# A change to a kernel

A Trainium2 kernel in raw Bass. Each change is traced through the code before it is run; then its result is given, and at the end why.

## The inputs

From the reference program:

~~~python
D_MODEL = 1024
BATCH = 1
SEQ = 512
DEPTH = 1
CHUNK = 64
N_META = 16
BLOCK = math.gcd(N_META, CHUNK)
N_MIXERS = 2
N_LAYERS_A = (DEPTH + N_MIXERS - 1) // N_MIXERS
N_LAYERS_B = DEPTH // N_MIXERS
EPS = 1e-6
D_FF = 2816
A_HEADS = 8
A_DK = D_MODEL // 2 // A_HEADS
A_DV = D_MODEL // A_HEADS
A_CONV = 4
A_QK = A_HEADS * A_DK
A_V = A_HEADS * A_DV
A_COLS = 2 * A_QK + 2 * A_V + 2 * A_HEADS
B_HEADS = 8
B_DK = 128
B_DV = D_MODEL // B_HEADS
B_F = B_HEADS * B_DK
B_I = B_HEADS * B_DV
B_COLS = 2 * B_F + 2 * B_I
MLA_HEADS = 8
Q_LORA_RANK = 256
KV_LORA_RANK = 128
QK_NOPE_DIM = 64
QK_ROPE_DIM = 32
V_HEAD_DIM = 64
MLA_SCALE = (QK_NOPE_DIM + QK_ROPE_DIM) ** -0.5
Q_BLOCK = 128
RET_HEADS = 8
RET_HEAD_DIM = 64
RET_CHUNK = 128
D_MIX = MLA_HEADS * V_HEAD_DIM + RET_HEADS * RET_HEAD_DIM
ROPE_THETA = 10000.0
D_IN = sum(IN_SIZES)
SPLIT_POINTS = tuple(int(s) for s in np.cumsum(IN_SIZES)[:-1])
_drawn_inputs = setup_inputs
def setup_inputs(seed=0):
    out = dict(first_inputs(seed))
    for name, value in second_inputs(seed + 1).items():
        if name != "x":
            out[name + "_2"] = value
    return out
def setup_inputs(seed=0):
    import zlib
    import numpy as np
    out = dict(_drawn_inputs(seed))
    spreads = {}
    factors = {'a_conv_b': 3.867,
     'ffn1_norm_2': 8.0,
     'mix_norm_2': 5.395,
     'q_norm_2': 8.0,
     'kv_norm_2': 8.0,
     'ffn2_norm_2': 23.261}
    for name, (base, spread) in spreads.items():
        noise = np.random.default_rng([zlib.crc32(name.encode()), seed]).standard_normal(out[name].shape)
        drawn = base * np.exp(spread * noise) if base else spread * noise
        out[name] = __import__('jax').numpy.asarray(drawn.astype(out[name].dtype))
    for name, factor in factors.items():
        out[name] = (out[name] * factor).astype(out[name].dtype)
    return out
~~~

## The kernel

This version passes the check below. Parts that the changes do not touch are left out, as marked.

~~~python
from contextlib import ExitStack
import numpy as np
import concourse.bass as bass
from concourse import mybir
F32 = mybir.dt.float32
F32R = mybir.dt.float32r
I32 = mybir.dt.int32
ACT = mybir.ActivationFunctionType
ALU = mybir.AluOpType
AX_X = mybir.AxisListType.X
P = 128
D = 1024
KD = D // P
META = 16
SEQ = 512
TOK = META + SEQ
HALF = TOK // 2
DFF = 2816
KF = DFF // P
EPS = 1e-6
CH = SEQ // P
HEADS = 8
A_DK = 64
A_QK = HEADS * A_DK
A_V = D
CONV = 4
Q_RANK, KV_RANK, ROPE_DIM, NOPE, V_DIM = 256, 128, 32, 64, 64
QK_DIM = NOPE + ROPE_DIM
MLA_SCALE = QK_DIM ** -0.5
RET_DIM = 64
RET = HEADS * RET_DIM
ROPE_THETA = 10000.0
WIN = SEQ + SEQ - P
SLOTS = 4
UNIT = 1024
STARTED = 1
AHEAD = SLOTS - 1
# ... lines 38 to 52 left out
NCONST = _n
# ... lines 54 to 78 left out
def program(nc, dram, out, stop=99):
    ctx = ExitStack()
    def sb(name, shape, dt=F32):
        return ctx.enter_context(nc.sbuf_tensor(name, shape, dt))
    def region(tensors):
        with ExitStack() as r:
            return {n: r.enter_context(nc.sbuf_tensor(n, s, dt)) for n, s, dt in tensors}
# ... lines 86 to 89 left out
    def sems(stage, names):
        return {n: ctx.enter_context(nc.semaphore(f"{stage}_{n}")) for n in names}
    hT = sb("hT", [P, KD * TOK])
    raw = sb("raw", [P, SLOTS, UNIT])
    whi = sb("whi", [P, SLOTS, UNIT], F32R)
    wlo = sb("wlo", [P, SLOTS, UNIT], F32R)
    wa = sb("wa", [P, 2 * TOK])
    wb = sb("wb", [P, 2 * TOK])
    sq = sb("sq", [P, 2 * TOK])
    acc = sb("acc", [P, TOK])
    rbc = sb("rbc", [P, TOK])
# ... lines 101 to 142 left out
    ps = ctx.enter_context(nc.psum_tensor("ps", [P, 8, 512], F32))
    def cols(n):
        return (0, TOK) if n == TOK else (META, SEQ)
    def tile(buf, k, n, start=0):
        o, w = cols(n)
        ap = buf[:, bass.ds(k * TOK + o, w)]
        return ap.rearrange("p (a n) -> p a n", a=2) if n == TOK else ap
    def bank(b, n, rows=P):
        return ps[0:rows, b:b + 2, 0:HALF] if n == TOK else ps[0:rows, b, :]
    def pieces(b, n):
        if n == TOK:
            return [(ps[:, b + c, 0:HALF], HALF * c, HALF) for c in range(2)]
        return [(ps[:, b, :], META, SEQ)]
    def gain(name, k):
        return vec[:, VEC[name] + k:VEC[name] + k + 1]
    def kcols(w, c0, n, k0=0, kn=KD):
        return w[k0 * P:(k0 + kn) * P, c0:c0 + n].rearrange("(k p) n -> p k n", p=P)
    FFN_PIECES = [(0, 8), (8, 8), (16, KF - 16)]
    NU_UP, NU_DOWN = 2 * KF, KD * len(FFN_PIECES)
    NU_FFN = NU_UP + NU_DOWN
    w1, w2 = dram["a_w_in"][0], dram["w_in_2"][0]
    VCOL = 2 * A_QK
    OCOL = VCOL + A_V
    GCOL = OCOL + A_V
    units1 = [kcols(w1, m * P, P) for m in range(8)] + [kcols(w1, GCOL, 2 * HEADS)]
    units1 += [kcols(w1, VCOL + 512 * n, 512, 2 * j, 2) for n in range(2) for j in range(4)]
    units1 += [kcols(w1, OCOL + m * P, P) for m in range(8)]
    units1 += [kcols(dram["a_w_out"][0], m * P, P) for m in range(8)]
    c_kv, c_kpe = Q_RANK, Q_RANK + KV_RANK
    c_rq = c_kpe + ROPE_DIM
    c_rk, c_rv, c_rg = c_rq + RET, c_rq + 2 * RET, c_rq + 3 * RET
    units2 = [kcols(w2, m * P, P) for m in range(2)] + [kcols(w2, c_kv, P), kcols(w2, c_kpe, ROPE_DIM)]
    units2 += [kcols(w2, c + m * P, P) for c in (c_rq, c_rk) for m in range(4)]
    units2 += [kcols(w2, c_rv, 512, 2 * j, 2) for j in range(4)]
    units2 += [kcols(w2, c_rg + m * P, P) for m in range(4)]
    units2 += [kcols(dram["w_uq_2"][0], 384 * j, 384, 0, 2) for j in range(2)]
    units2 += [kcols(dram["w_ukv_2"][0], 0, 1024, 0, 1)]
    units2 += [kcols(dram["w_o_2"][0], m * P, P) for m in range(8)]
    f_in, f_out = dram["ffn_w_in"][0], dram["ffn_w_out"][0]
    FFNS = [
# ... lines 183 to 189 left out
    U_M1 = NU_FFN
# ... lines 191 to 197 left out
    raw_loaded = [ctx.enter_context(nc.semaphore(f"raw_loaded{s}")) for s in range(SLOTS)]
    hi_done, lo_done, unit_done = (ctx.enter_context(nc.semaphore(n)) for n in ("hi_done", "lo_done", "unit_done"))
    def slot_view(buf, u, a, n):
        return buf[:, u % SLOTS, 0:a * n].rearrange("p (a n) -> p a n", a=a)
    init = sems("init", ["x0", "x1", "x2", "x3", "meta", "ident", "gains", "vecs", "const", "turned", "h_ready", "eps"])
    NORM = ["sq_ready", "summed", "hi_ready", "x_ready"]
    OUTP = ["v_ready", "sq_ready", "acc_done"]
    norm_s, out_s = sems("norm", NORM), sems("out", OUTP)
    res_s = sems("res", ["t_ready", "h_ready"])
    ffn_s = sems("ffn", ["gate_scaled", "silu_done", "banks_free", "product", "hi_ready", "hid_ready"])
    r_s = sems("rms", ["sums", "root", "recip", "spread", "ready"])
    norm_at = [dict(sq_ready=KD * i, summed=i, hi_ready=KD * i, x_ready=KD * i) for i in range(6)]
    out_at = [dict(v_ready=(KD + 2) * i, sq_ready=KD * i, acc_done=(KD + 2) * i) for i in range(6)]
    res_at = [dict(t_ready=KD * i, h_ready=KD * i) for i in range(3)]
    ffn_at = [dict(gate_scaled=KF * i, silu_done=KF * i, banks_free=(KF + 2) * i, product=KF * i, hi_ready=KF * i,
                   hid_ready=(KF + 2) * i) for i in range(4)]
    N0, R0, N1, R1, N2, R2, N3, N4, N5, N6 = range(10)
    R_TOK = {N0: TOK, R0: TOK, N1: TOK}
    r_at = [dict(sums=i, root=i, recip=i, spread=i,
                 ready=sum(2 if j in R_TOK else 1 for j in range(i))) for i in range(10)]
    a1 = sems("mlstm", ["const", "z_ready", "conv_done", "qk_ready", "pad", "gates_read", "neg_abs", "softplus",
                        "nm_ready", "em_ready", "v_ready", "v_split", "qk_hi", "qk_split", "S_hi", "S_split", "og_raw", "og_ready", "a_turned", "acol_ready", "bc_done",
                        "E_ready", "dots", "S_ready", "num_done", "num_kept", "rden", "d_turned", "rb_done", "y_ready",
                        "y_hi", "y_split"])
    a2 = sems("mix2", ["const", "pos", "decay", "raw_ready", "swapped", "swap_used", "roped", "angle", "trig",
                       "csq", "cstat", "croot", "cnorm", "chi", "csplit", "rg_ready", "rv_ready", "lg1", "lg2", "lg_ready",
                       "arg", "dec_ready", "dots", "RS_ready", "o_done", "ob_ready", "mean", "cent", "csq2",
                       "var", "rroot", "r_ready", "r_hi", "r_split", "dec_used"])
    a3 = sems("mla", ["q_part", "cosine", "q_raw", "swapped", "q_ready", "k_part", "k_ready", "kpe_ready", "v_part",
                      "v_ready", "dots", "max_ready", "P_exp", "P_ready", "turned", "PT_act", "PT_dve",
                      "o_done", "o_hi", "o_split"])
    fin_s = sems("fin", ["t_ready", "turned", "kept_act", "stored"])
    steps = {e: ctx.enter_context(nc.semaphore(f"{e}_step")) for e in ("dve", "act")}
    step_count = {"dve": 0, "act": 0}
    def link(e, name, ins):
        step_count[name] += 1
        ins.then_inc(steps[name], 1)
        e.wait_ge(steps[name], step_count[name])
    def load_ffn(sp, f):
        u0 = f["u0"]
        first = 0
        if u0 == 0:
            for j in range(SLOTS):
                src = kcols(f["gate"] if j % 2 == 0 else f["up"], (f["gc"] if j % 2 == 0 else f["uc"]) + (j // 2) * P, P)
                sp.dma_start(slot_view(raw, j, KD, P), src).then_inc(raw_loaded[j], 16)
            first = 1
        with sp.Fori(first, KF // 2) as i:
            for j in range(4):
                u = u0 + j
                sp.wait_ge(lo_done, 4 * i + (u - SLOTS + 1))
                w, c = (f["gate"], f["gc"]) if j % 2 == 0 else (f["up"], f["uc"])
                src = w.rearrange("(k p) n -> p k n", p=P)[:, :, bass.ds(i * (2 * P) + (c + (j // 2) * P), P)]
                sp.dma_start(slot_view(raw, u, KD, P), src).then_inc(raw_loaded[u % SLOTS], 16)
        u0 += NU_UP
        with sp.Fori(0, 2) as i:
            for j in range(4):
                for q, (k0, kn) in enumerate(FFN_PIECES):
                    u = u0 + 3 * j + q
                    sp.wait_ge(lo_done, 12 * i + (u - SLOTS + 1))
                    src = f["down"][k0 * P:(k0 + kn) * P, :].rearrange("(k p) n -> p k n", p=P)
                    sp.dma_start(slot_view(raw, u, kn, P), src[:, :, bass.ds(i * (4 * P) + j * P, P)]) \
                      .then_inc(raw_loaded[u % SLOTS], 16)
    def load_units(sp, u0, units):
        for j, src in enumerate(units):
            u = u0 + j
            sp.wait_ge(lo_done, u - SLOTS + 1)
            sp.dma_start(slot_view(raw, u, src.shape[1], src.shape[2]), src).then_inc(raw_loaded[u % SLOTS], 16)
    def prog_sync(sp):
        for c in range(CH):
            sp.dma_start(x_tok[:, c, :], dram["x"][0, c * P:(c + 1) * P, :]).then_inc(init[f"x{c}"], 16)
        load_ffn(sp, FFNS[0])
        load_units(sp, U_M1, units1)
        load_ffn(sp, FFNS[1])
        load_ffn(sp, FFNS[2])
        load_units(sp, U_M2, units2)
        load_ffn(sp, FFNS[3])
        for c in range(CH):
            sp.wait_ge(fin_s["kept_act"], 2 * (c + 1))
            sp.dma_start(out[0, c * P:(c + 1) * P, :], fin["otok"][:, c, :]).then_inc(fin_s["stored"], 16)
        sp.wait_ge(fin_s["stored"], 16 * CH)
    def pool_lo(pool, u0, u1):
        def lo(u, r=0):
            pool.wait_ge(hi_done, SLOTS * r + (u + 1))
            pool.tensor_tensor(wlo[:, u % SLOTS, :], raw[:, u % SLOTS, :], whi[:, u % SLOTS, :].bitcast(F32),
                               ALU.subtract).then_inc(lo_done, 1)
        whole = (u1 - u0) // SLOTS
        if whole > 0:
            with pool.Fori(0, whole) as r:
                for j in range(SLOTS):
                    lo(u0 + j, r)
# ... lines 288 to 294 stand in the diff
        for h in range(HEADS):
            for q, (j, w) in enumerate(S_PARTS):
                e = e_tile(h, j, None, w)
                pool.wait_ge(a1["S_hi"], 3 * h + q + 1)
                pool.tensor_tensor(e_tile(h, j, m1r["E_r"], w), e, e_tile(h, j, Shi, w).bitcast(F32), ALU.subtract) \
                    .then_inc(a1["S_split"], 1)
# ... lines 301 to 304 left out
    def pool_rope(pool):
        rows = slice(NOPE, QK_DIM)
# ... lines 307 to 329 left out
        pool_lo(pool, U_M2 + 20 + AHEAD, UNITS)
    cursor = [0]
    def split_hi(act, u, reg=None, stride=0):
        s = u % SLOTS
        if reg is None:
            if u >= UNITS:
                return
            act.wait_ge(raw_loaded[s], 16 * (u // SLOTS + 1))
            if u >= SLOTS:
                act.wait_ge(unit_done, STARTED + u - SLOTS + 1)
        else:
            act.wait_ge(raw_loaded[s], reg * (16 * stride // SLOTS) + 16 * (u // SLOTS + 1))
            act.wait_ge(unit_done, STARTED + reg * stride + (u - SLOTS + 1))
        act.activation(whi[:, s, :], raw[:, s, :], ACT.Copy).then_inc(hi_done, 1)
    def split_to(act, last):
        while cursor[0] <= min(last + AHEAD, UNITS - 1):
            split_hi(act, cursor[0])
            cursor[0] += 1
    def act_root(act, i):
        at, n = r_at[i], R_TOK.get(i, SEQ)
        c0 = 0 if n == TOK else 1
        act.wait_ge(r_s["sums"], at["sums"] + 1)
        act.activation(rcol[:, c0:], ps[:, 7, c0:CH + 1], ACT.Sqrt, scale=1.0 / D, bias=eps[:, :]) \
           .then_inc(r_s["root"], 1)
# ... lines 354 to 359 stand in the diff
    def act_norm(act, i, n, source, offset, squares, name, g0):
        s, at = norm_s, norm_at[i]
        for k in range(KD):
            act.wait_ge(source, offset + k + 1)
            act.activation(tile(xhi, k, n), tile(hT, k, n), ACT.Copy, scale=gain(name, g0 + k)) \
               .then_inc(s["hi_ready"], 1)
            if squares:
                act.activation(tile(sqbuf, k, n), tile(hT, k, n), ACT.Square).then_inc(s["sq_ready"], 1)
    def act_ffn(act, i):
        f, s, at = FFNS[i], ffn_s, ffn_at[i]
        n, u0 = f["n"], f["u0"]
        def gated(r, b):
            act.wait_ge(s["gate_scaled"], at["gate_scaled"] + r * 2 + (b + 1))
            act.activation(tile(wa, b, n), tile(wa, b, n), ACT.Silu).then_inc(s["silu_done"], 1)
            act.wait_ge(s["product"], at["product"] + r * 2 + (b + 1))
# ... lines 375 to 380 left out
                for e in (2 * b + AHEAD, 2 * b + AHEAD + 1):
                    split_hi(act, u0 + e, r, 4)
                gated(r, b)
        cursor[0] += NU_UP - 4
    def act_out(act, i, n, add, u0, per):
# ... lines 386 to 392 stand in the diff
            else:
                act.wait_ge(unit_done, STARTED + d * per + (u0 + per * (j + 1)))
                value = out_bank(i, j % 4, n)
            act.activation(tile(sq, j % 2, n), value, ACT.Square).then_inc(s["sq_ready"], 1)
        if u0 + 8 * per >= UNITS:
# ... lines 398 to 407 left out
    def act_mlstm(act):
        s, u0 = a1, U_M1
        for m in range(8):
            split_to(act, u0 + m)
            if m >= 1:
                act.wait_ge(s["conv_done"], m)
                act.activation(m1["qkT"][:, (m - 1) * TOK:m * TOK], cacc((m - 1) % 2), ACT.Silu) \
                   .then_inc(s["qk_ready"], 1)
        act.wait_ge(s["conv_done"], 8)
        act.activation(m1["qkT"][:, 7 * TOK:8 * TOK], cacc(1), ACT.Silu).then_inc(s["qk_ready"], 1)
        split_to(act, u0 + 8)
        act.wait_ge(s["neg_abs"], 1)
        link(act, "act", act.activation(gc, gc, ACT.Exp))
        act.activation(gc, gc, ACT.Ln, bias=ones[0:HEADS, 0:1]).then_inc(s["softplus"], 1)
        for n in range(2):
            split_to(act, u0 + 9 + 4 * n + 3)
            act.wait_ge(unit_done, STARTED + u0 + 9 + 4 * n + 4)
            for c in V_ORDER:
                hi, _, bank_, r = v_part(n, c)
                act.activation(hi, bank_, ACT.Copy, scale=r).then_inc(s["v_ready"], 1)
# ... lines 428 to 433 left out
        act.wait_ge(s["const"], 32)
        act.activation(m1r["selcol_r"][:, :], m1["selcol"][:, :], ACT.Copy).then_inc(s["qk_hi"], 1)
        act.wait_ge(unit_done, STARTED + u0 + 25)
# ... lines 437 to 460 left out
    def act_mix2(act):
        s, u0 = a2, U_M2
# ... lines 463 to 465 left out
        for e in range(12):
            split_to(act, u0 + e)
            if e == 1:
                for k in range(2):
                    act.wait_ge(s["raw_ready"], k + 1)
                    act.activation(sq[:, k * TOK:k * TOK + SEQ], m2["cq"][:, k, :], ACT.Square).then_inc(s["csq"], 1)
            if e == 2:
                act.wait_ge(s["raw_ready"], 3)
                act.wait_ge(s["cstat"], 1)
                act.activation(sq[:, 0:SEQ], m2["ckv"][:, :], ACT.Square).then_inc(s["csq"], 1)
# ... lines 476 to 493 left out
        act.wait_ge(unit_done, STARTED + u0 + 16)
# ... lines 495 to 514 left out
        for h in range(2, HEADS + 1):
            m = h // 2 - 1
            if h % 2 == 0:
                act.wait_ge(s["o_done"], m + 1)
                act.activation(tile(wa, m % 2, SEQ), ps[:, m % 2, :], ACT.Copy).then_inc(s["ob_ready"], 1)
            if h + 1 < HEADS:
                decays(h + 1)
            if h % 2 == 0:
                act.wait_ge(s["cent"], m + 1)
                act.activation(tile(sq, m % 2, SEQ), tile(wa, m % 2, SEQ), ACT.Square).then_inc(s["csq2"], 1)
# ... lines 525 to 527 left out
    def act_deviation(act, m):
        act.wait_ge(a2["var"], m + 1)
        link(act, "act", act.activation(rbc[:, 0:SEQ], ps[:, 7, :], ACT.Ln, bias=eps[:, :]))
        act.activation(rbc[:, 0:SEQ], rbc[:, 0:SEQ], ACT.Exp, scale=-0.5).then_inc(a2["rroot"], 1)
    def act_ret_hi(act, m):
        act.wait_ge(a2["r_ready"], m + 1)
        act.activation(tile(xhi, 4 + m, SEQ), tile(wa, m % 2, SEQ), ACT.Copy).then_inc(a2["r_hi"], 1)
    def act_mla(act):
        s, u0 = a3, U_M2 + 20
        act.wait_ge(a2["dec_used"], CH * HEADS)
        for h in range(HEADS):
# ... lines 539 to 543 left out
            if h % 4 == 3:
                act.wait_ge(unit_done, STARTED + u0 + h // 4 + 1)
# ... lines 546 to 551 left out
        for c in range(CH):
            if c < CH - 1:
                act.wait_ge(s["v_part"], c + 1)
            else:
                act.wait_ge(unit_done, STARTED + u0 + 3)
            act.activation(m3["vm"][:, c, :], ps[:, 6 + c % 2, :], ACT.Copy).then_inc(s["v_ready"], 1)
# ... lines 558 to 588 left out
    def prog_scalar(act):
        act.dma_start(ident[:, :], dram["const"][:, CONST["ident"]]).then_inc(init["ident"], 16)
# ... lines 591 to 595 left out
        for name, n in VEC_ROWS:
            src = rows[name] if name in rows else dram[name].rearrange("a (k p) -> (a k) p", p=P)
            act.dma_start(vrows[VEC[name]:VEC[name] + n, :], src).then_inc(init["gains" if name == "norm_gains" else "vecs"], 16)
            if name == "norm_gains":
                act.dma_start(meta_tok[:, :], dram["meta_tokens"]).then_inc(init["meta"], 16)
        act.dma_start(ones[:, :], dram["const"][:, CONST["ones"]]).then_inc(init["const"], 16)
        act.dma_start(gateb[:, :], dram["a_gate_b"].rearrange("a (t h) -> h (a t)", t=2),
                      allow_slow_non_contiguous=True).then_inc(init["const"], 16)
# ... lines 604 to 613 left out
        for name in ("tri", "selcol"):
            act.dma_start(m1[name][:, :], dram["const"][:, CONST[name]]).then_inc(a1["const"], 16)
# ... lines 616 to 632 left out
        for name in ("permpe", "perm", "block", "invf", "relpos", "relneg"):
            act.dma_start(m2[name][:, :], dram["const"][:, CONST[name]]).then_inc(a2["const"], 16)
# ... lines 635 to 648 left out
        act.wait_ge(r_s["recip"], r_at[N6]["recip"] + 1)
# ... lines 650 to 665 left out
    def v_part(n, c):
        rows, j = (META, 0) if c < 0 else (P, c + 1)
        hi, lo = ((m1["vm_hi"], m1["vm_lo"]) if c < 0 else (m1["v_hi"][:, c], m1["v_lo"][:, c]))
        half = slice(n * 512, (n + 1) * 512)
        return hi[:, half], lo[:, half], ps[0:rows, V_BANK[n][c], :], rcol[0:rows, j:j + 1]
    ga, gb = wa[0:HEADS, 0:TOK], wa[0:HEADS, TOK:2 * TOK]
    gc, go = wb[0:HEADS, 0:TOK], wb[0:HEADS, TOK:2 * TOK]
    V_ORDER = [0, -1, 1, 2, 3]
    V_BANK = [{0: 0, 1: 1, 2: 2, 3: 3, -1: 4}, {0: 5, 1: 6, 2: 7, 3: 0, -1: 4}]
    QK_BANK = [4, 5, 6, 7, 2]
    def dve_rms(v, i):
        s, at, n = r_s, r_at[i], R_TOK.get(i, SEQ)
        c0 = 0 if n == TOK else 1
        v.wait_ge(s["root"], at["root"] + 1)
        v.reciprocal(rcol[:, c0:], rcol[:, c0:]).then_inc(s["recip"], 1)
    def r_ready(v, i):
        v.wait_ge(r_s["ready"], r_at[i]["ready"] + (2 if i in R_TOK else 1))
    def lo_of_x(v, i, k, n, name, g0):
        v.wait_ge(norm_s["hi_ready"], norm_at[i]["hi_ready"] + k + 1)
        v.scalar_tensor_tensor(out=tile(xlo, k, n), in0=tile(hT, k, n), scalar=gain(name, g0 + k),
                               in1=tile(xhi, k, n).bitcast(F32), op0=ALU.mult, op1=ALU.subtract) \
         .then_inc(norm_s["x_ready"], 1)
    def sum_square(v, i, k, n):
        def add(a, b, *needs):
# ... lines 690 to 694 left out
        if k % 2 == 1:
            v.wait_ge(norm_s["sq_ready"], norm_at[i]["sq_ready"] + k + 1)
# ... lines 697 to 707 left out
    def dve_ffn(v, i, rms):
        f, s, at, n, u0 = FFNS[i], ffn_s, ffn_at[i], FFNS[i]["n"], FFNS[i]["u0"]
        r_ready(v, rms)
        with v.Fori(0, KF // 2) as r:
            for b in range(2):
                v.wait_ge(unit_done, STARTED + r * 4 + (u0 + 2 * b + 1))
                v.wait_ge(s["banks_free"], at["banks_free"] + r * 2 + (b + 1))
                v.tensor_tensor(tile(wa, b, n), bank(2 * b if n == TOK else b, n), tile(rbc, 0, n), ALU.mult) \
                 .then_inc(s["gate_scaled"], 1)
                v.wait_ge(s["silu_done"], at["silu_done"] + r * 2 + (b + 1))
                v.wait_ge(unit_done, STARTED + r * 4 + (u0 + 2 * b + 2))
                v.wait_ge(s["hid_ready"], at["hid_ready"] + r * 2 + (b + 1))
                v.tensor_tensor(tile(wb, b, n), tile(wa, b, n), bank(4 + 2 * b if n == TOK else 2 + b, n), ALU.mult) \
                 .then_inc(s["banks_free"], 1)
                v.wait_ge(s["banks_free"], at["banks_free"] + r * 2 + (b + 3))
                v.tensor_tensor(tile(wb, b, n), tile(wb, b, n), tile(rbc, 0, n), ALU.mult).then_inc(s["product"], 1)
                v.wait_ge(s["hi_ready"], at["hi_ready"] + r * 2 + (b + 1))
                v.tensor_tensor(tile(hid_lo, r * 2 + b, n), tile(wb, b, n),
                                tile(hid_hi, r * 2 + b, n).bitcast(F32), ALU.subtract).then_inc(s["hid_ready"], 1)
    def free_ffn(v):
# ... lines 728 to 734 stand in the diff
        with v.Fori(0, 2) as r:
            for j in range(4):
                if add is not None:
                    v.wait_ge(unit_done, STARTED + r * (4 * per) + (u0 + per * (j + 1)))
# ... lines 739 to 757 stand in the diff
                v.tensor_tensor(tile(wa, k % 2, n), tile(value, k, n), tile(rbc, 0, n), ALU.mult).then_inc(s["t_ready"], 1)
            if k >= 2:
                lo_of_x(v, norm, k - 2, n, name, g0)
    def dve_mlstm(v):
        s, u0 = a1, U_M1
# ... lines 763 to 765 left out
        v.memset(go, 1.0).then_inc(s["pad"], 1)
        v.wait_ge(s["pad"], 1)
        r_ready(v, N1)
        for m in range(8):
            b = m % 2
            v.wait_ge(unit_done, STARTED + u0 + m + 1)
            if m >= 2:
                v.wait_ge(s["conv_done"], m - 1)
            v.tensor_tensor(zpad(b)[:, 3:3 + TOK].rearrange("p (a n) -> p a n", a=2), bank(2 * (m % 3), TOK),
                            tile(rbc, 0, TOK), ALU.mult).then_inc(s["z_ready"], 1)
            v.wait_ge(s["z_ready"], m + 1)
            if m >= 2:
                v.wait_ge(s["qk_ready"], m - 1)
            w = [gain("a_conv_w", 8 * j + m) for j in range(CONV)]
            link(v, "dve", v.tensor_scalar(cacc(b), zpad(b)[:, 3:3 + TOK], w[3], gain("a_conv_b", m), ALU.mult, ALU.add))
            for j in (2, 1):
                link(v, "dve", v.scalar_tensor_tensor(out=cacc(b), in0=zpad(b)[:, j:j + TOK], scalar=w[j], in1=cacc(b),
                                                      op0=ALU.mult, op1=ALU.add))
            v.scalar_tensor_tensor(out=cacc(b), in0=zpad(b)[:, 0:TOK], scalar=w[0], in1=cacc(b), op0=ALU.mult,
                                   op1=ALU.add).then_inc(s["conv_done"], 1)
        v.wait_ge(unit_done, STARTED + u0 + 9)
        g2 = [x.rearrange("p (a n) -> p a n", a=2) for x in (ga, gb)]
        rg2 = tile(rbc, 0, TOK)[0:HEADS]
        link(v, "dve", v.tensor_tensor(g2[0], bank(4, TOK, HEADS), rg2, ALU.mult))
        v.tensor_tensor(g2[1], bank(6, TOK, HEADS), rg2, ALU.mult).then_inc(s["gates_read"], 1)
        link(v, "dve", v.tensor_scalar(ga, ga, gateb[:, 0:1], None, ALU.add))
        v.wait_ge(s["gates_read"], 1)
        link(v, "dve", v.tensor_scalar(gb, gb, gateb[:, 1:2], None, ALU.add))
        v.scalar_tensor_tensor(out=gc, in0=gb, scalar=-1.0, in1=gb, op0=ALU.mult, op1=ALU.min).then_inc(s["neg_abs"], 1)
        v.wait_ge(s["softplus"], 1)
        link(v, "dve", v.scalar_tensor_tensor(out=gb, in0=gb, scalar=0.0, in1=gc, op0=ALU.min, op1=ALU.subtract))
        link(v, "dve", v.tensor_tensor_scan(gc, go, gb, 0.0, ALU.mult, ALU.add))
        link(v, "dve", v.tensor_tensor(ga, ga, gc, ALU.subtract))
        link(v, "dve", v.tensor_tensor_scan(gb, ga, ga, 0.0, ALU.max, ALU.max))
        link(v, "dve", v.tensor_tensor(gc, gc, gb, ALU.add))
# ... lines 801 to 803 left out
        for n in range(2):
            for q, c in enumerate(V_ORDER):
                hi, lo, bank_, r = v_part(n, c)
                v.wait_ge(s["v_ready"], 5 * n + q + 1)
# ... lines 808 to 813 left out
        for m in range(8):
            v.wait_ge(unit_done, STARTED + u0 + 17 + m + 1)
            v.tensor_tensor(tile(m1["y"], m, SEQ), ps[:, 1 + m % 2, :], rbc[:, META:TOK], ALU.mult).then_inc(s["og_raw"], 1)
# ... lines 817 to 827 left out
        v.wait_ge(a1["const"], 32)
# ... lines 829 to 871 left out
    def dve_normed(v, m):
        ob = tile(wa, m % 2, SEQ)
        v.wait_ge(a2["rroot"], m + 1)
        v.tensor_tensor(ob, ob, rbc[:, 0:SEQ], ALU.mult).then_inc(a2["r_ready"], 1)
# ... lines 876 to 881 left out
    def dve_mix2(v):
        s, u0 = a2, U_M2
# ... lines 884 to 887 left out
        v.wait_ge(s["const"], 96)
# ... lines 889 to 908 left out
        def rope(r):
# ... lines 910 to 919 left out
            v.tensor_tensor(x, x, tmp, ALU.add).then_inc(s["roped"], 1)
# ... lines 921 to 924 left out
        def leave(e):
            rows = ROPE_DIM if e == 3 else P
            v.wait_ge(unit_done, STARTED + u0 + at_unit[e] + 1)
            dst = raws[at_unit[e]]
            v.scalar_tensor_tensor(out=dst, in0=ps[0:rows, mix_bank(e), :], scalar=RET_DIM ** -0.5 if 8 <= e < 12 else 1.0,
                                   in1=rbc[0:rows, META:TOK], op0=ALU.mult, op1=ALU.mult).then_inc(s["raw_ready"], 1)
        def latents(step):
            if step == 0:
                v.wait_ge(s["croot"], 2)
                for k in range(3):
                    x = latent(k)[0]
                    r0 = 0 if k < 2 else TOK
                    v.scalar_tensor_tensor(out=x, in0=x, scalar=gain("q_norm_2", k) if k < 2 else gain("kv_norm_2", 0),
                                           in1=wb[:, r0:r0 + SEQ], op0=ALU.mult, op1=ALU.mult).then_inc(s["cnorm"], 1)
# ... lines 939 to 973 left out
        after = {}
# ... lines 975 to 993 left out
    def dve_mla(v):
        s, u0 = a3, U_M2 + 20
        rows = slice(NOPE, QK_DIM)
        for h in range(HEADS):
# ... lines 998 to 1001 left out
            link(v, "dve", v.tensor_tensor(tmp, m3["sinm"][rows, :], ps[rows, 2 + h % 2, :], ALU.mult))
            v.wait_ge(s["cosine"], h + 1)
            v.tensor_tensor(x, x, tmp, ALU.add).then_inc(s["q_ready"], 1)
            v.tensor_copy(m3["kT"][rows, h, :], m3["kpe"][rows, :]).then_inc(s["kpe_ready"], 1)
            if h == 1:
                dve_normed(v, 3)
            if h == 2:
                dve_ret_lo(v, 3)
        def maximum(h, c):
            g = CH * h + c
            v.wait_ge(s["dots"], g + 1)
            link(v, "dve", v.reduce_max(small[:, 24 + c:25 + c], ps[:, c % 2, :], AX_X))
            if h >= 1:
                v.wait_ge(s["P_exp"], g - CH + 1)
            v.tensor_scalar(small[:, c:c + 1], small[:, 24 + c:25 + c], -MLA_SCALE, None, ALU.mult) \
             .then_inc(s["max_ready"], 1)
        def scale(h, c):
            v.wait_ge(s["P_exp"], CH * h + c + 1)
            link(v, "dve", v.reciprocal(small[:, 16 + c:17 + c], small[:, 8 + c:9 + c]))
# ... lines 1021 to 1052 left out
    def prog_vector(v):
# ... lines 1054 to 1056 left out
        v.tensor_copy(vec[:, 0:NGAINS], ps[:, 5, 0:NGAINS]).then_inc(init["h_ready"], 1)
# ... lines 1058 to 1060 left out
        for k in range(KD):
            v.wait_ge(init["turned"], 3 + k)
            v.tensor_copy(hv[:, k, META:TOK], ps[:, k % 4, :]).then_inc(init["h_ready"], 1)
        v.wait_ge(init["turned"], KD + 3)
        v.tensor_copy(vec[:, NGAINS:], ps[:, 5, NGAINS:NVEC]).then_inc(init["h_ready"], 1)
# ... lines 1066 to 1070 left out
        dve_out(v, 0, TOK, ybuf, NU_UP, 3, gains=(8, 0.5))
# ... lines 1072 to 1084 left out
        free_out(v, 2, SEQ)
        dve_ffn(v, 1, N2)
        dve_out(v, 2, SEQ, ybuf, FFNS[1]["u0"] + NU_UP, 3, gains=(40, 0.5))
        dve_rms(v, R2)
        free_ffn(v)
        dve_res(v, 2, SEQ, ybuf, R2, 3, "ffn1_norm_2", 0)
        for k in range(1, KD):
            sum_square(v, 3, k, SEQ)
        dve_rms(v, N3)
        free_out(v, 3, SEQ)
        dve_ffn(v, 2, N3)
        dve_out(v, 3, SEQ, hT, FFNS[2]["u0"] + NU_UP, 3, add=0.5)
        dve_norm(v, 4, SEQ, "mix_norm_2", 0)
        dve_rms(v, N4)
        dve_mix2(v)
        free_out(v, 4, SEQ)
        dve_mla(v)
        dve_out(v, 4, SEQ, hT, U_M2 + 23, 1, add=1.0)
        free_ffn(v)
        dve_norm(v, 5, SEQ, "ffn2_norm_2", 0)
        dve_rms(v, N5)
        free_out(v, 5, SEQ)
        dve_ffn(v, 3, N5)
        dve_out(v, 5, SEQ, hT, FFNS[3]["u0"] + NU_UP, 3, add=0.5)
        for k in range(KD):
            v.tensor_scalar(fin["fin"][:, k, :], tile(hT, k, SEQ), gain("final_norm_2", k), None, ALU.mult) \
             .then_inc(fin_s["t_ready"], 1)
        dve_rms(v, N6)
    NORM_OF_FFN = [0, 2, 3, 5]
    def out_bank(i, j, n):
        return bank(2 * (j % 2) if n == TOK else j % 2 + (0 if i == 1 else 4), n)
    def product(pe, outs, lhs, rhs, first, last):
        n = 0
        for l, r in ((0, 0), (0, 1), (1, 0)):
            for o, x in zip(outs, rhs):
                ins = pe.matmul(o, lhs[l], x[r], start=first and n == 0, stop=last and n == 2)
            n += 1
        return ins
    def w_tile(u, k, n=P, c0=0, width=P):
        return [w[:, u % SLOTS, k * n + c0:k * n + c0 + width] for w in (whi, wlo)]
    def x_cols(k, o, w):
        return [x[:, k * TOK + o:k * TOK + o + w] for x in (xhi, xlo)]
    def project(pe, b, n, u, norm=None, width=P, wn=P):
        for k in range(KD):
            if norm is not None:
                pe.wait_ge(norm_s["x_ready"], norm_at[norm]["x_ready"] + k + 1)
            p = pieces(b, n)
            ins = product(pe, [o[0:width] for o, _, _ in p], w_tile(u, k, wn, 0, width), [x_cols(k, o, w) for _, o, w in p],
                          k == 0, k == KD - 1)
        return ins
    def column_sums(pe, sources, n):
        chunks = ([(0, 0)] if n == TOK else []) + [(c + 1, META + c * P) for c in range(CH)]
        for c, o in chunks:
            for q, (buf, o0) in enumerate(sources):
                ins = pe.matmul(ps[:, 7, c:c + 1], buf[:, o0 + o:o0 + o + P], ones[:, 0:1], start=q == 0,
                                stop=q == len(sources) - 1, skip_group_check=True)
# ... lines 1141 to 1147 stand in the diff
    def first_tiles(pe, norm, n, banks, units):
        for k in range(KD):
            pe.wait_ge(norm_s["x_ready"], norm_at[norm]["x_ready"] + k + 1)
            for b, u in zip(banks, units):
                if k == 0:
                    pe.wait_ge(lo_done, u + 1)
                p = pieces(b, n)
                ins = product(pe, [o for o, _, _ in p], w_tile(u, k), [x_cols(k, o, w) for _, o, w in p], k == 0, k == KD - 1)
                if k == KD - 1:
                    ins.then_inc(unit_done, 1)
    def spread(pe, rms):
        pe.wait_ge(r_s["recip"], r_at[rms]["recip"] + 1)
        if rms in R_TOK:
# ... lines 1161 to 1163 left out
        ins.then_inc(r_s["spread"], 1)
    def pe_ffn(pe, i, norm, rms, acc_of=None):
        f, s, at, n, u0 = FFNS[i], ffn_s, ffn_at[i], FFNS[i]["n"], FFNS[i]["u0"]
        def unit(r, b, g, between=None):
            u = u0 + 2 * b + g
            pe.wait_ge(lo_done, r * 4 + (u + 1))
            pe.wait_ge(s["banks_free"], at["banks_free"] + r * 2 + (b + 1))
# ... lines 1171 to 1176 left out
            ins.then_inc(unit_done, 1)
# ... lines 1178 to 1192 left out
        else:
            pe.wait_ge(s["banks_free"], at["banks_free"] + 1)
            first_tiles(pe, norm, n, (0, 4) if n == TOK else (0, 2), (u0, u0 + 1))
            unit(0, 1, 0, sums)
        if n == TOK:
            pe.wait_ge(r_s["ready"], r_at[rms]["ready"] + 2)
# ... lines 1199 to 1203 left out
        if n == TOK:
            pe.wait_ge(s["gate_scaled"], at["gate_scaled"] + KF)
        u0 += NU_UP
        v_at = out_at[[0, 2, 3, 5][i]]["v_ready"]
        with pe.Fori(0, 2) as r:
            for j in range(4):
                pe.wait_ge(out_s["v_ready"], v_at + r * 4 + (j + 1))
                b = 2 * (j % 2) if n == TOK else 4 + j % 2
                p = pieces(b, n)
                for q, (k0, kn) in enumerate(FFN_PIECES):
                    u = u0 + 3 * j + q
                    pe.wait_ge(lo_done, r * 12 + (u + 1))
                    for k in range(k0, k0 + kn):
                        if j == 0:
                            pe.wait_ge(s["hid_ready"], at["hid_ready"] + k + 3)
# ... lines 1219 to 1221 left out
                    ins.then_inc(unit_done, 1)
    def pe_out(pe, i, u0, order, ready):
        s, at = out_s, out_at[i]
        with pe.Fori(0, 2) as r:
            for j in range(4):
                pe.wait_ge(s["v_ready"], at["v_ready"] + r * 4 + (j + 1))
                pe.wait_ge(lo_done, r * 4 + (u0 + j + 1))
                for q, k in enumerate(order):
# ... lines 1230 to 1232 left out
                    ins = product(pe, [ps[:, j % 2 + (0 if i == 1 else 4), :]], w_tile(u0 + j, k), [x_cols(k, META, SEQ)], q == 0, q == KD - 1)
                ins.then_inc(unit_done, 1)
    def pe_mlstm(pe):
        s, u0 = a1, U_M1
        first_tiles(pe, 1, TOK, (0, 2), (u0, u0 + 1))
        for m in range(2, 8):
            pe.wait_ge(lo_done, u0 + m + 1)
            if m == 3:
                spread(pe, N1)
            if m >= 3:
                pe.wait_ge(s["z_ready"], m - 2)
            project(pe, 2 * (m % 3), TOK, u0 + m, None).then_inc(unit_done, 1)
            if m == 2:
                sum_norm(pe, 1, TOK)
        pe.wait_ge(lo_done, u0 + 9)
        pe.wait_ge(r_s["ready"], r_at[N1]["ready"] + 2)
        pe.wait_ge(s["z_ready"], 6)
        for g in range(2):
            for k in range(KD):
                p = pieces(4 + 2 * g, TOK)
                ins = product(pe, [o[0:HEADS] for o, _, _ in p], w_tile(u0 + 8, k, 2 * HEADS, g * HEADS, HEADS),
                              [x_cols(k, o, w) for _, o, w in p], k == 0, k == KD - 1)
        ins.then_inc(unit_done, 1)
        pe.wait_ge(s["z_ready"], 8)
        pe.wait_ge(s["gates_read"], 1)
        for n in range(2):
            for j in range(4):
                u = u0 + 9 + 4 * n + j
                pe.wait_ge(lo_done, u + 1)
                for kk in range(2):
                    k = 2 * j + kk
                    for c in (0, 1, 2, 3, -1):
                        if n == 1 and k == 0 and c in (3, -1):
                            pe.wait_ge(s["v_split"], 1 if c == 3 else 2)
                        rows = META if c < 0 else P
                        x = x_cols(k, 0 if c < 0 else META + P * c, rows)
                        ins = product(pe, [ps[0:rows, V_BANK[n][c], :]], x, [w_tile(u, kk, 512, 0, 512)], k == 0, k == KD - 1)
                ins.then_inc(unit_done, 1)
        pe.wait_ge(s["v_split"], 5)
        pe.wait_ge(s["nm_ready"], 1)
# ... lines 1273 to 1279 left out
        for m in range(8):
# ... lines 1281 to 1283 left out
            project(pe, 1 + m % 2, SEQ, u0 + 17 + m, None).then_inc(unit_done, 1)
# ... lines 1285 to 1297 left out
        pe.wait_ge(s["qk_ready"], 8)
        pe.wait_ge(s["const"], 32)
# ... lines 1300 to 1344 left out
    def pe_mix2(pe):
        s, u0 = a2, U_M2
        def swap(r):
# ... lines 1348 to 1350 left out
            if r == 0:
                pe.wait_ge(s["const"], 96)
# ... lines 1353 to 1357 left out
        for e in range(12):
# ... lines 1359 to 1366 left out
            ins.then_inc(unit_done, 1)
# ... lines 1368 to 1374 left out
            if e == 3:
                pe.wait_ge(s["csq"], 3)
                pe.matmul(ps[:, 3, :], ones[:, :], sq[:, 0:SEQ], start=True, stop=True).then_inc(s["cstat"], 1)
# ... lines 1378 to 1380 left out
        for j in range(4):
# ... lines 1382 to 1387 left out
            ins.then_inc(unit_done, 1)
            if j == 0:
                swap(8)
        for m in range(4):
            pe.wait_ge(lo_done, u0 + 16 + m + 1)
            pe.wait_ge(s["raw_ready"], 11 + m)
            project(pe, m % 2, SEQ, u0 + 16 + m, None).then_inc(unit_done, 1)
# ... lines 1395 to 1419 left out
    def pe_mean(pe, m):
        pe.wait_ge(a2["ob_ready"], m + 1)
        pe.matmul(ps[:, 6, :], m2["block"][:, :], tile(wa, m % 2, SEQ), start=True, stop=True).then_inc(a2["mean"], 1)
    def pe_variance(pe, m):
        pe.wait_ge(a2["csq2"], m + 1)
        pe.matmul(ps[:, 7, :], m2["block"][:, :], tile(sq, m % 2, SEQ), start=True, stop=True).then_inc(a2["var"], 1)
    def pe_mla(pe):
        s, u0 = a3, U_M2 + 20
# ... lines 1428 to 1435 left out
        for h in range(HEADS):
# ... lines 1437 to 1444 left out
            ins.then_inc(unit_done if hh == 3 else s["q_part"], 1)
# ... lines 1446 to 1461 left out
        for c in range(CH):
            if c >= 2:
                pe.wait_ge(s["v_ready"], c - 1)
            o = ps[:, 6 + c % 2, :].rearrange("p (h c) -> p h c", h=HEADS)
            product(pe, [o], [x[:, c * P:(c + 1) * P] for x in lat], [wv], True, True) \
                .then_inc(s["v_part"] if c < CH - 1 else unit_done, 1)
# ... lines 1468 to 1484 left out
        pe.wait_ge(s["v_ready"], CH)
# ... lines 1486 to 1504 left out
    def prog_tensor(pe):
# ... lines 1506 to 1508 left out
        pe.transpose(ps[0:16, 6, 0:16], ident[0:16, 0:16], ident[0:16, 0:16]).then_inc(unit_done, STARTED)
# ... lines 1510 to 1516 left out
        for k in range(KD):
            if k >= 4:
                pe.wait_ge(init["h_ready"], k - 2)
# ... lines 1520 to 1524 left out
        pe.wait_ge(init["const"], 32)
# ... lines 1526 to 1528 left out
        pe.wait_ge(r_s["ready"], r_at[R0]["ready"] + 2)
# ... lines 1530 to 1533 left out
        pe.wait_ge(r_s["ready"], r_at[R1]["ready"] + 1)
# ... lines 1535 to 1537 left out
        pe.wait_ge(r_s["ready"], r_at[R2]["ready"] + 1)
# ... lines 1539 to 1546 left out
        for c in range(CH):
            for j in range(2):
# ... lines 1549 to 1551 left out
                for k in range(4):
                    pe.wait_ge(fin_s["t_ready"], 4 * j + k + 1)
                    ins = pe.transpose(ps[:, g % 4, k * P:(k + 1) * P], fin["fin"][:, 4 * j + k, c * P:(c + 1) * P], ident[:, :])
                ins.then_inc(fin_s["turned"], 1)
    with ctx:
        block = ctx.enter_context(nc.Block())
        @block.sync
        def _(sp):
            prog_sync(sp)
        @block.gpsimd
        def _(pool):
            prog_gpsimd(pool)
        @block.scalar
        def _(act):
            prog_scalar(act)
        @block.vector
        def _(v):
            prog_vector(v)
        @block.tensor
        def _(pe):
            prog_tensor(pe)
_UNUSED = {"b_w_in", "b_f_bias", "b_lb_raw", "b_g_norm", "b_w_out"}
def kernel(**inputs):
# ... lines 1575 to 1578 left out
    for name, value in inputs.items():
# ... lines 1580 to 1583 left out
        dram[name] = nc.dram_tensor(f"in_{name}", a.shape, mybir.dt.from_np(a.dtype), kind="ExternalInput").ap()
    arrays["in_const"] = constants()
    dram["const"] = nc.dram_tensor("in_const", (P, NCONST), F32, kind="ExternalInput").ap()
# ... lines 1587 to 1590 left out
~~~

## The check

Each version is built for the chip and then run in the instruction-level simulator with its race detector on. The run must end, and the outputs must be finite and agree with the reference within bounds. A version can fail by a data race, a semaphore race, a deadlock, NaN or inf, wrong values, a read of memory that it has not written, or a refusal by the build. The simulator fills memory that was never written with NaN and refuses most reads of bytes that still belong to an earlier tile.

## Change 1, to the kernel above

~~~diff
--- before.py
+++ after.py
@@ -288,7 +288,7 @@
         for u in range(u0 + whole * SLOTS, u1):
             lo(u)
     def pool_res(pool, i, n):
-        for k in range(KD):
+        for k in range(1, KD):
             pool.wait_ge(res_s["t_ready"], res_at[i]["t_ready"] + k + 1)
             pool.tensor_tensor(tile(hT, k, n), tile(hT, k, n), tile(wa, k % 2, n), ALU.add).then_inc(res_s["h_ready"], 1)
     def pool_products(pool):
@@ -354,6 +354,8 @@
         if i == N6:
             return
         act.wait_ge(r_s["spread"], at["spread"] + 1)
+        if i in (R1, R2):
+            act.wait_ge(res_s["t_ready"], res_at[1 if i == R1 else 2]["t_ready"] + 1)
         act.activation(rbc[:, META:TOK], ps[:, 6, :], ACT.Copy).then_inc(r_s["ready"], 1)
         if n == TOK:
             act.activation(rbc[:, 0:META], ps[:, 7, 16:16 + META], ACT.Copy).then_inc(r_s["ready"], 1)
@@ -386,7 +388,7 @@
         s, at = out_s, out_at[i]
         split_to(act, u0 - 1)
         def square(d, j):
-            act.wait_ge(s["acc_done"], at["acc_done"] + d + (j + 1))
+            act.wait_ge(s["acc_done"], at["acc_done"] + d + (j + 2))
             if add:
                 act.wait_ge(s["v_ready"], at["v_ready"] + d + (j + 3))
                 value = tile(hT, d + j, n)
@@ -728,7 +730,8 @@
         v.memset(cell[:, 0:1], 0.0).then_inc(ffn_s["banks_free"], 2)
         v.memset(cell[:, 1:2], 0.0).then_inc(ffn_s["hid_ready"], 2)
     def free_out(v, i, n):
-        v.memset(tile(acc, 0, n), 0.0).then_inc(out_s["acc_done"], 2)
+        v.memset(tile(sq, 1, n), 0.0).then_inc(out_s["acc_done"], 1)
+        v.memset(tile(acc, 0, n), 0.0).then_inc(out_s["acc_done"], 1)
         v.memset(cell[:, 2:3], 0.0).then_inc(out_s["v_ready"], 2)
     def dve_out(v, i, n, value, u0, per, gains=None, add=None):
         s, at = out_s, out_at[i]
@@ -739,19 +742,31 @@
                     v.scalar_tensor_tensor(out=tile(value, r * 4 + j, n), in0=out_bank(i, j, n), scalar=add,
                                            in1=tile(value, r * 4 + j, n), op0=ALU.mult, op1=ALU.add) \
                      .then_inc(s["v_ready"], 1)
-                v.wait_ge(s["sq_ready"], at["sq_ready"] + r * 4 + (j + 1))
+                if at["sq_ready"] + j > 0:
+                    v.wait_ge(s["sq_ready"], at["sq_ready"] + r * 4 + j)
                 v.wait_ge(s["acc_done"], at["acc_done"] + r * 4 + (j + 2))
-                v.tensor_tensor(tile(acc, 0, n), tile(acc, 0, n), tile(sq, j % 2, n), ALU.add) \
+                v.tensor_tensor(tile(acc, 0, n), tile(acc, 0, n), tile(sq, (j + 1) % 2, n), ALU.add) \
                  .then_inc(s["acc_done"], 1)
                 if add is None:
+                    v.wait_ge(s["sq_ready"], at["sq_ready"] + r * 4 + (j + 1))
                     g0, factor = gains
                     g = vec[:, bass.ds(r * 4 + (VEC["norm_gains"] + g0 + j), 1)]
                     v.tensor_scalar(tile(value, r * 4 + j, n), out_bank(i, j, n), g, factor, ALU.mult, ALU.mult) \
                      .then_inc(s["v_ready"], 1)
     def dve_res(v, i, n, value, rms, norm, name, g0):
         s, at = res_s, res_at[i]
-        r_ready(v, rms)
-        for k in range(KD + 2):
+        if n == TOK:
+            r_ready(v, rms)
+            r0 = tile(rbc, 0, n)
+        else:
+            v.wait_ge(r_s["spread"], r_at[rms]["spread"] + 1)
+            r0 = ps[:, 6, :]
+        v.tensor_tensor(tile(wa, 0, n), tile(value, 0, n), r0, ALU.mult).then_inc(s["t_ready"], 1)
+        v.wait_ge(s["t_ready"], at["t_ready"] + 1)
+        v.tensor_tensor(tile(hT, 0, n), tile(hT, 0, n), tile(wa, 0, n), ALU.add).then_inc(s["h_ready"], 1)
+        if n == SEQ:
+            r_ready(v, rms)
+        for k in range(1, KD + 2):
             if k < KD:
                 if k >= 2:
                     v.wait_ge(s["h_ready"], at["h_ready"] + k - 1)
@@ -1141,7 +1156,8 @@
         ins.then_inc(r_s["sums"], 1)
     def sum_out(pe, i, n):
         pe.wait_ge(out_s["acc_done"], out_at[i]["acc_done"] + KD + 2)
-        column_sums(pe, [(acc, 0)], n)
+        pe.wait_ge(out_s["sq_ready"], out_at[i]["sq_ready"] + KD)
+        column_sums(pe, [(acc, 0), (sq, (KD - 1) % 2 * TOK)], n)
     def sum_norm(pe, i, n):
         pe.wait_ge(norm_s["summed"], norm_at[i]["summed"] + 1)
         column_sums(pe, [(sqbuf, 0), (sqbuf, 4 * TOK)], n)
~~~

### Trace

1. The hunks in order.
   - `pool_res` starts at k=1, so Pool gives one fewer `h_ready` per residual.
   - `act_root` waits on `res_s["t_ready"]` for R1 and R2 before copying PSUM bank 6 to `rbc`.
   - `act_out.square` waits `acc_done` at `d + j + 2` instead of `d + j + 1`.
   - `free_out` zeroes `tile(sq, 1, n)` as well as `acc`, one `acc_done` each.
   - `dve_out` adds the other half of `sq`, with a reduced `sq_ready` wait and a second one before the evacuation when `add is None`.
   - `dve_res` does tile 0 on Vector, reading bank 6 directly for SEQ.
   - `sum_out` waits for `sq_ready` KD and adds `sq` at offset TOK.

2. `pool_res` with `dve_res`. Tile 0: product gives `t_ready` 1, the sum waits for it and gives `h_ready` 1. Pool's k=1 waits `t_ready` 2, given by a Vector instruction later in the FIFO than the tile 0 sum. The total stays 1 + 7 = 8, matching `h_ready=KD * i`. Can Pool's increment satisfy a wait meant for tile 0? It comes only after the Vector increments, so value 1 is always tile 0. At k=2 `wa` slot 0 is rewritten after `h_ready` 1, its reader's completion. At k=3 the wait is 2, Pool's k=1. The handover holds.

3. Bank 6 at R1 and R2. PE writes bank 6 and gives `spread`; Vector waits `spread` and reads `ps[:, 6, :]`, 512 columns, against 512 of `tile(wa, 0, SEQ)`. The Trainium skill on PSUM says that two engines in one bank and quadrant collide even on reads. Does ACT's copy overlap? It waits `t_ready` +1, which is that Vector read's completion. The product has just one PSUM tensor input, so it is legal. Vector waits only on `spread`, so no cycle with ACT appears. `r_ready` then precedes k=1, which reads `rbc`. The next PE work there waits on `ready`, now later than both reads. For R0, TOK keeps `r_ready` first. This closes.

4. Delayed addition, counts relative to `at`. `free_out` brings `acc_done` to 2; add k brings it to k+3. Add k reads `sq` slot (k+1)%2, holding square k-1. Square k overwrites square k-2 in slot k%2, read by add k-1, completing at k+2. ACT's wait is k+2. Trips: k=0 waits 2; k=1 waits 3, after add 0 read the zeroed slot; k=4 waits 6; k=7 waits 9. Consistent.

5. `if at["sq_ready"] + j > 0` is decided at build time, while r is a loop register. For i=0, j=0 the wait is missing also at r=1, where add 4 reads square 3. Is that a race? For i=0 `add is None`, so trip r=0, j=3 waited `sq_ready` 4 before its evacuation, ahead on the same queue. Closed. For i≥1 the wait is emitted: k=4 waits 8i+4. In the `add` form ACT squares `hT`, not the bank, so the bank needs no square wait there.

6. `sum_out`: `acc` holds squares 0..6 after add 7; square 7 sits in slot 1, offset 1*TOK. `column_sums` reads `o0 + o`, giving TOK+META+128c for SEQ, the region of `tile(sq, 1, SEQ)`. It waits `sq_ready` 8. The sum is complete provided that slot 1 was zero at add 0.

7. Who touches slot 1 between each `free_out` and its add 0? For i=3 and i=5, `free_out` follows `dve_rms`, whose `root` wait follows the PE sums, and the printed ffn code uses `wa` and `wb`, not `sq`. For i=2 the printed line sits just before `dve_ffn`, whose printed code leaves `sq` alone; the lines ahead of it are not all printed. For i=1 the call is in left-out lines and is not judged.

8. For i=4 the order is `dve_mix2(v)`, `free_out(v, 4, SEQ)`, `dve_mla(v)`, `dve_out(v, 4, ...)`. In `act_mix2`, h=8 gives m=3: ACT waits `cent` 4 and runs `act.activation(tile(sq, m % 2, SEQ), tile(wa, m % 2, SEQ), ACT.Square)` into slot 1, giving `csq2` 4. PE's `pe_variance` m=3 reads `tile(sq, 1, SEQ)` and gives `var` 4. So slot 1 is not idle at the end of mix2.

9. Does anything order Vector's memset against those two? The Vector wait behind both is `rroot` 4, in `dve_normed(v, 3)`, and that is called inside `dve_mla` at h == 1, after `free_out`. Before `free_out`, the needed normalizations are m ≤ 2, with `rroot` ≤ 3. The chain variance → var 4 → rroot 4 reaches Vector only after the memset. The old `free_out` touched just `acc` and `cell`, so it had no such need.

10. Where does Vector issue the m=3 centring? The tail of `dve_mix2` (975 to 993) is left out.
    - If it is there, the memset follows `cent` 4 on the Vector queue, and PE's read comes behind ACT's Square, which that same increment releases: write against PE's read, unordered.
    - If it is in the left-out lines of `dve_mla`, the memset comes first and ACT then overwrites the zeros, so add 0 of i=4 adds a stale m=3 square into the row sums.

    Neither placement leaves a zeroed slot guaranteed. Only an unprinted Vector wait on `var` 4 would help, and the later `rroot` 4 wait at h == 1 suggests that stage is deliberately deferred.

11. Weighing. The residual handover, bank 6 and the slot counts close. The memset of `sq` slot 1 before `dve_mla` has no order with PE's variance read. The forecast is that the race detector reports this access first; wrong sums are the secondary outcome if the centring comes later.

Verdict before the run: it fails with a data race (chance of passing: 9 in 100).

### Result

The version failed with a data race.

~~~text
RaceCondition: Single-core race (core 0)
WRITE(sq) without proper synchronization with prior op READ(sq) which is PE instruction #8565, but this WRITE is only synchronized with PE instructions through #8558.
Prior Instruction I-9817 :  PE Matmult wait:S[mix2_csq2]>=4 out=[dt.float32@ps_set+3584:[[4096, 128], [1, 512]]] in=[dt.float32@sq_set+544:[[1056, 128], [1, 512]], dt.float32@block_set:[[128, 128], [1, 128]]] start_tensor_calc=True stop_tensor_calc=True tile_size=(128, 128) tile_position=(0, 0)  update:S[mix2_var]++1
Current Instruction I-4452 : DVE Memset wait:S[dve_step]>=119 out=[dt.float32@sq_set+544:[[1056, 128], [1, 512]]] mode=Const constant=0  update:S[out_acc_done]++1
~~~

## Trying a fix

Steps 8 to 10 found this. PE #8565, I-9817, is the `pe_variance` m=3 read behind `mix2_csq2` 4; I-4452 is the memset of `sq` slot 1 in `free_out(v, 4, SEQ)`, ordered only through PE #8558. The call belongs after `dve_mla`, which waits `rroot` 4.

~~~diff
--- before.py
+++ after.py
@@ -1113,6 +1113,6 @@
         dve_rms(v, N4)
         dve_mix2(v)
+        dve_mla(v)
         free_out(v, 4, SEQ)
-        dve_mla(v)
         dve_out(v, 4, SEQ, hT, U_M2 + 23, 1, add=1.0)
         free_ffn(v)
~~~

`dve_normed(v, 3)` inside `dve_mla` waits `rroot` 4, which follows `var` 4 and ACT's Square, so the moved memset is ordered after both and the zeros sit directly before add 0. Every count stays. PE's and ACT's output stages wait longer for `v_ready` and `acc_done`, but nothing printed in `dve_mla` waits for them. The left-out `free_out` for i=1 and wrong values hidden by the race remain the risk. Chance of passing: 82 in 100.

The patched version failed with a data race.

~~~text
RaceCondition: Single-core race (core 0)
READ(hT) without proper synchronization with prior op WRITE(hT) which is DVE instruction #1063, but this READ is only synchronized with DVE instructions through #1062.
Prior Instruction I-5101 : DVE TensorScalarPtr out=[dt.float32@hT_set:R[DVE_tmp_5099][[4224, 128], [1, 512]]] in=[dt.float32@ps_set+2560:[[4096, 128], [1, 512]], 0.5, dt.float32@hT_set:R[DVE_tmp_5099][[4224, 128], [1, 512]]] op0=AluOpType.mult reverse0=False op1=AluOpType.add reverse1=False apply_transpose=False is_tensor_scalar_addr=False is_scalar_tensor_tensor=True is_tensor_tensor_scan=False negate_second_output=False  update:S[out_v_ready]++1
[cut]
~~~

### A second try, on top of the first

The first fault is gone; another that it hid now shows. I-5101, DVE #1063, writes `hT` from PSUM offset 2560, bank 5 (odd j), with factor 0.5, so it is i=3 or i=5. The reader's line is cut; it is likely the `fin["fin"]` loop on Vector after i=5, which has no wait. The old add 7 waited `sq_ready` 8, whose Square followed `v_ready` 10 and so write 7. The changed `r * 4 + j` wait stops at `sq_ready` 7. The last wait, `acc_done` 9, reaches add 6, #1062, just before write 7, #1063. The loop needs `v_ready` at 50 + KD + 2 = 60. After i=3 and i=4 `lo_of_x` waits `hi_ready`, given by ACT after its Square, so only this reader needs it.

~~~diff
--- before.py
+++ after.py
@@ -1122,4 +1122,5 @@
         dve_ffn(v, 3, N5)
         dve_out(v, 5, SEQ, hT, FFNS[3]["u0"] + NU_UP, 3, add=0.5)
+        v.wait_ge(out_s["v_ready"], out_at[5]["v_ready"] + KD + 2)
         for k in range(KD):
             v.tensor_scalar(fin["fin"][:, k, :], tile(hT, k, SEQ), gain("final_norm_2", k), None, ALU.mult) \
~~~

`free_out` gives 2 and the eight writes give 8, so the wait is met exactly when write 7 of i=5 completes, by instructions ahead on the same queue; no deadlock can follow. The `fin["fin"]` reads are then ordered after every `hT` write. The multiply order and the square sums stay. What remains is a reader in left-out lines that leaned on the old `sq_ready` wait, or wrong values seen only at the end. Chance of passing: 87 in 100.

The patched version passed the check.

The pass bears out both orders. Both are cures, on waits for the real completions; no chip ran the patched version. Given up: `free_out` for i=4 comes after all of `dve_mla`, so the output stage cannot start beside its end. "only this reader needs it" rested on the left-out `dve_norm`. That #1062 is add 6 and #1063 is write 7 was inferred from the order of the loop; the message names neither iteration, and its line for the reader is cut. The pass fits the reader that the second try named.

## Why change 1 failed

Rule one, from the first message: a write needs synchronization with the earlier read on another engine. The old `free_out` wrote only `acc` and `cell`, so its place before `dve_mla` needed no order with the m=3 users of `sq`. Behind `dve_mla` the memset also follows the Square.

A chip could be harmed: the Trainium skill's architecture page calls unsynced concurrent access a real hazard. Zeros landing during the read spoil the variance (not run).

Rule two: queue order does not make a Vector read after a Vector write safe. The Trainium skill's VectorE page says that the DRAIN does not do it and a semaphore does. Before the change the full `sq_ready` wait carried that order by way of ACT. Here add 7 and the reads of tiles 0 to 6 stand between write and read of tile 7; in that page's measurements one intervening op removed the stale read, so harm on a chip is unlikely.

The trace in hindsight. The forecast was right. Steps 8 and 9 decided it: m=3 uses slot 1, and `rroot` 4 is waited for only after the memset. Step 10 has a false claim, "Only an unprinted Vector wait on `var` 4 would help": an earlier wait on `rroot` 4 would too, since `act_deviation` waits `var` 4 first. The `rroot` ≤ 3 of step 9 and the two placements in step 10 rested on left-out lines. The result settles the placement if `cent` comes from Vector, as is likely: the PE read waits `csq2` 4 and came before the memset, so the m=3 centring was issued before it. The pair of memset and ACT Square is not named by the message. Steps 4 to 6 checked the reduced `sq_ready` wait for `sq` and the banks, but not what else it ordered: the last `hT` write before Vector's own read.

To carry over. When an initialising memset is extended to a scratch buffer shared by phases, list that buffer's last readers and writers on other engines at each call site, and check that the memset's engine has already waited on their completion, not just on an earlier step of the same chain. When a wait is reduced, list every access that it ordered indirectly, those of its own engine included.
